# A change to a kernel

A Trainium2 kernel in raw Bass for eight cores. Each change is traced through the code before it is run; then its result is given, and at the end why.

## The inputs

From the reference program:

~~~python
D_MODEL = 2048
BATCH = 1
SEQ = 256
DEPTH = 1
D_MIX = D_MODEL
D_CONV = D_MIX // 2
CONV_GROUPS = 16
CONV_WIDTH = 3
D_MLSTM = D_MIX - D_CONV
MLSTM_HEADS = 4
MLSTM_HEAD_DIM = D_MLSTM // MLSTM_HEADS
MLSTM_CHUNK = 64
N_KEYS = 128
N_EXPERTS = N_KEYS * N_KEYS
PEER_HEADS = 8
PEER_TOPK = 16
D_KEY = 256
PEER_BLOCK = 128
EPS = 1e-6
D_IN_PROJ = 3 * D_CONV + 4 * D_MLSTM + 2 * MLSTM_HEADS
kernel_name = "hymba_conv_mlstm_peer_layer"
_drawn_inputs = setup_inputs
def setup_inputs(seed: int = 0) -> dict:
    key = jax.random.key(seed)
    ks = jax.random.split(key, 16)
    f32 = jnp.float32
    nrm = lambda k, shape, s: jax.random.normal(k, shape, f32) * s
    x = jax.random.normal(ks[0], (BATCH, SEQ, D_MODEL), f32)
    norm_mix_g = 1.0 + nrm(ks[1], (DEPTH, D_MODEL), 0.02)
    w_in = nrm(ks[2], (DEPTH, D_MODEL, D_IN_PROJ), D_MODEL ** -0.5)
    b_igate = nrm(ks[3], (DEPTH, MLSTM_HEADS), 0.1)
    b_fgate = jnp.linspace(3.0, 6.0, MLSTM_HEADS, dtype=f32)[None, :] + nrm(ks[4], (DEPTH, MLSTM_HEADS), 0.1)
    conv_w = nrm(ks[5], (DEPTH, CONV_WIDTH, D_CONV), CONV_WIDTH ** -0.5)
    mlstm_norm_g = 1.0 + nrm(ks[6], (DEPTH, D_MLSTM), 0.02)
    w_out = nrm(ks[7], (DEPTH, D_MIX, D_MODEL), D_MIX ** -0.5)
    norm_ffn_g = 1.0 + nrm(ks[8], (DEPTH, D_MODEL), 0.02)
    w_query = nrm(ks[9], (DEPTH, D_MODEL, PEER_HEADS * D_KEY), D_MODEL ** -0.5)
    sub_keys_1 = nrm(ks[10], (DEPTH, N_KEYS, D_KEY // 2), (D_KEY // 2) ** -0.5)
    sub_keys_2 = nrm(ks[11], (DEPTH, N_KEYS, D_KEY // 2), (D_KEY // 2) ** -0.5)
    expert_u = nrm(ks[12], (DEPTH, N_EXPERTS, D_MODEL), D_MODEL ** -0.5)
    expert_v = nrm(ks[13], (DEPTH, N_EXPERTS, D_MODEL), PEER_HEADS ** -0.5)
    norm_final_g = 1.0 + nrm(ks[14], (D_MODEL,), 0.02)
    return {"x": x, "norm_mix_g": norm_mix_g, "w_in": w_in, "b_igate": b_igate,
            "b_fgate": b_fgate, "conv_w": conv_w, "mlstm_norm_g": mlstm_norm_g,
            "w_out": w_out, "norm_ffn_g": norm_ffn_g, "w_query": w_query,
            "sub_keys_1": sub_keys_1, "sub_keys_2": sub_keys_2, "expert_u": expert_u,
            "expert_v": expert_v, "norm_final_g": norm_final_g}
def setup_inputs(seed=0):
    import zlib
    import numpy as np
    out = dict(_drawn_inputs(seed))
    spreads = {}
    factors = {'b_igate': 200.0, 'mlstm_norm_g': 11.384, 'norm_final_g': 21.516, 'norm_ffn_g': 11.915}
    for name, (base, spread) in spreads.items():
        noise = np.random.default_rng([zlib.crc32(name.encode()), seed]).standard_normal(out[name].shape)
        drawn = base * np.exp(spread * noise) if base else spread * noise
        out[name] = __import__('jax').numpy.asarray(drawn.astype(out[name].dtype))
    for name, factor in factors.items():
        out[name] = (out[name] * factor).astype(out[name].dtype)
    return out
~~~

## The kernel

This version passes the check below. Parts that the changes do not touch are left out, as marked.

~~~python
from contextlib import ExitStack
import concourse.bass as bass
from concourse import mybir
ALU = mybir.AluOpType
ACT = mybir.ActivationFunctionType
AX_X = mybir.AxisListType.X
F32 = mybir.dt.float32
U32 = mybir.dt.uint32
P = 128
CORES = 8
EPS = 1e-6
LOWEST = -3.4028234663852886e38
FAR = 1e30
EXP_FLOOR = -200.0
T, D = 256, 2048
OWN = T // CORES
C = D // P
UC = C // 2
NH, DH = 4, 256
DC, DM = 1024, 1024
NK, DK = 128, 128
PH, TOPK = 8, 16
HALF = TOPK // 2
BLOCK = D // 4
UW = 2048
MATRICES = (("q", 8), ("k", 8), ("cx", 8), ("cc", 8), ("v", 8), ("cb", 8), ("o", 8), ("out", 16),
            ("query0", 8), ("query1", 8))
FIRST = {}
WEIGHT_TILES = 0
for _name, _n in MATRICES:
    FIRST[_name] = WEIGHT_TILES
    WEIGHT_TILES += _n
SLOTS = 16
SHARES = 4
NAMED_BANKS = ((4, 7, 6, 4), (4, 5, 6, 7))
SPREAD_BANKS = (5, 7)
SMALL = {}
SMALL_W = 0
# ... lines 39 to 42 left out
def hybrid_layer(nc, x, small, gains, weights, expert_u, expert_v, out):
    with ExitStack() as ctx:
        def sb(name, shape, dt=F32):
            return ctx.enter_context(nc.sbuf_tensor(name, shape, dt))
        def sem(name):
            return ctx.enter_context(nc.semaphore(name))
# ... lines 49 to 51 left out
        work = sb("work", [P, 2 * D])
        gate_w = work[:, :].rearrange("p (g k m) -> p g k m", g=2, m=P)
        G = work[:, 0:D]
        GT = work[:, D:2 * D].rearrange("p (k m) -> p k m", m=P)
# ... lines 56 to 61 left out
        place = sb("place", [P, T])
        part = lambda name: smalls[:, SMALL[name]]
        same_token, iota16 = part("same_token"), place[:, 0:TOPK]
# ... lines 65 to 69 left out
        Z, E, LF, F_SUM, A, ONES, VALID = (rows[:, i, :] for i in range(7))
        SEEN_BIAS = rows[:, 3, :]
# ... lines 72 to 75 left out
        mixT = sb("mixT", [P, C, OWN])
        x1, xn2, u_nat = G[:, 0:BLOCK], G[:, BLOCK:2 * BLOCK], G[:, 3 * BLOCK:4 * BLOCK]
        xn2T = G[:, 2 * BLOCK:3 * BLOCK].rearrange("p (c m) -> p c m", m=P)
# ... lines 79 to 85 left out
        X_SQ, X_MS, X_ROOT, X_INV, X_TMP = (col(2 * i, 2) for i in range(5))
        M_MAX, F_OWN, M_T, LIMIT, NQ, DEN = (col(10 + i) for i in range(6))
        SQ, MS, ROOT, INV, TMP, WARM, EPS_COL, TOKEN_AHEAD = (col(16 + i) for i in range(8))
        area = x_nat[:, :, :].rearrange("p a d -> p (a d)")
        taken = [0]
        def after_window(words):
            taken[0] += words
            assert taken[0] <= 2 * D
            return area[:, taken[0] - words:taken[0]]
        pairs = lambda n: after_window(2 * n).rearrange("p (s n) -> p s n", s=2)
# ... lines 96 to 100 left out
        match = after_window(2 * TOPK * TOPK).rearrange("p (s k a) -> p s k a", s=2, a=TOPK)
        idx_f = pairs(TOPK)
        gate, dots, acts = pairs(TOPK), pairs(TOPK), pairs(TOPK)
        total = after_window(2)
        spread = after_window(2 * TOPK * OWN).rearrange("p (g k t) -> p g k t", g=2, t=OWN)
        idx, v_idx = sb("idx", [P, 2, TOPK], U32), sb("v_idx", [P, 2, TOPK], U32)
        unused = after_window(TOPK)
        own_spot, count = after_window(TOPK), after_window(TOPK * OWN)
        used = after_window(TOPK)
        nonzero = match.rearrange("p s k a -> p (s k a)").rearrange("p (k t) -> p k t", t=OWN)
        per_share = lambda: after_window(SHARES * TOPK).rearrange("p (r k) -> p r k", k=TOPK)
        four = lambda n: after_window(n * SHARES).rearrange("p (i r) -> p i r", r=SHARES)
        spot_i, spot_f, key, top_key = after_window(TOPK).bitcast(U32), after_window(TOPK), after_window(TOPK), after_window(HALF)
        share_key, share_i, share_acts, share = four(1), four(3).bitcast(U32), per_share(), four(1)
        alone, share_f, same_key = ([after_window(TOPK) for _ in range(3)], [four(3) for _ in range(3)],
                                    [per_share() for _ in range(3)])
        turned = sxT[:, :, :].rearrange("p k m -> p (k m)")
        named = (turned, work[:, D - TOPK:2 * D - TOPK])
        own_names, named_or_own = work[:, 2 * D - TOPK:2 * D], work[:, D - TOPK:2 * D]
        to_column = [t.rearrange("p (r n) -> p r n", r=SHARES) for t in (turned, work[:, D:2 * D], turned)]
        to_row = [rows[:, 2 * i:2 * i + 2, :].rearrange("p a t -> p (a t)").rearrange("p (r m) -> p r m", m=P)
                  for i in range(3)]
        products = [xnT[:, i * UC:(i + 1) * UC, :].rearrange("p k t -> p (k t)") for i in range(2)]
        ps = ctx.enter_context(nc.psum_tensor("ps", [P, 8, 512], F32))
        flat = ps[:, :, :].rearrange("p b n -> p (b n)")
# ... lines 126 to 157 left out
        s_done, s_copied, soft_in, soft_out, idx_ready, acts_ready, v_idx_ready, spread_ready = (
            sem("s_done"), sem("s_copied"), sem("soft_in"), sem("soft_out"), sem("idx_ready"), sem("acts_ready"),
            sem("v_idx_ready"), sem("spread_ready"))
        idx_named, names_copied, shares_found, routes_ready, shares_ready, main_ready, mixed = (
            sem("idx_named"), sem("names_copied"), sem("shares_found"), sem("routes_ready"), sem("shares_ready"),
            sem("main_ready"), sem("mixed"))
        spots_known = sem("spots_known")
        y_sum_done, y_root_done, out_ready = (
            sem("y_sum_done"), sem("y_root_done"), sem("out_ready"))
        def slot(n):
            return n % SLOTS
        def wait_landed(eng, n):
            if n < WEIGHT_TILES:
                eng.wait_ge(landed[slot(n)], 16 * (n // SLOTS + 1))
            else:
                eng.wait_ge(gathered[slot(n)], 16 * ((n - WEIGHT_TILES) // SLOTS + 1))
        def u_tile(g, k):
            return WEIGHT_TILES + TOPK * g + k
        def v_tile(g, k):
            return u_tile(g, k) + 2 * TOPK
        def last_of(name):
            return FIRST[name] + dict(MATRICES)[name]
        def free_slot(eng, n):
            before = n - SLOTS
            if before < 0:
                return
            if before < WEIGHT_TILES:
                eng.wait_ge(tile_used, before + 1)
                return
            m = before - WEIGHT_TILES
            if m < 2 * TOPK:
                eng.wait_ge(dotted, m + 1)
            else:
                eng.wait_ge(summed, m - 2 * TOPK + 1)
        with nc.Block() as block:
            @block.sync
            def _(sp):
                for a in range(2):
                    sp.dma_start(x_nat[:, a, :], x[a * P:(a + 1) * P, :]).then_inc(x_landed[a], 16)
                for n in range(WEIGHT_TILES):
                    free_slot(sp, n)
                    sp.dma_start(ring[:, slot(n), :], weights[n]).then_inc(landed[slot(n)], 16)
                sp.wait_ge(out_ready, 1)
                sp.dma_start(out[:, 0:T], x1[:, 0:T]).then_inc(out_stored, 16)
                sp.wait_ge(out_stored, 16)
                sp.wait_ge(rest_stored, 16)
            @block.gpsimd
            def _(pool):
                pool.memset(ident, 0.0).then_inc(constants, 1)
                pool.iota(place[:, :], [[1, T]], base=0, channel_multiplier=0,
                          allow_small_or_imprecise_dtypes=True).then_inc(constants, 1)
                pool.wait_ge(constants, 2)
                pool.affine_select(out=ident, in_=ident, compare_op=ALU.not_equal, fill=1.0, base=0,
                                   pattern=[[-1, P]], channel_multiplier=1).then_inc(constants, 1)
                pool.wait_ge(small_landed, 16)
                for g in range(2):
                    src = part("gate_w").rearrange("p (k n) -> p k n", k=C)[:, :, g * NH:(g + 1) * NH]
                    nc.gpsimd.tensor_copy(gate_w[:, g, :, :].rearrange("p k (h t) -> p k h t", h=NH),
                                          src.unsqueeze(3).broadcast_to([P, C, NH, OWN])).then_inc(gate_w_ready, 1)
                pool.wait_ge(sx_done, 4)
                pool.iota(own_spot, [[P, TOPK]], base=P, channel_multiplier=1,
                          allow_small_or_imprecise_dtypes=True).then_inc(spots_known, 1)
                pool.iota(count, [[1, TOPK * OWN]], base=0, channel_multiplier=0,
                          allow_small_or_imprecise_dtypes=True).then_inc(spots_known, 1)
                def routes(i):
                    pool.wait_ge(shares_found, i + 1)
                    pool.wait_ge(spots_known, 2)
                    for r in range(SHARES):
                        last = nc.gpsimd.tensor_scalar(to_row[i][:, r, :], place[:, 0:P], share_f[i][:, 1, r:r + 1], None, ALU.is_equal)
                    last.then_inc(routes_ready, 1)
                    for r in range(SHARES):
                        last = nc.gpsimd.tensor_scalar(to_column[i][:, r, :], count, share_f[i][:, 2, r:r + 1], None, ALU.is_equal)
                    last.then_inc(routes_ready, 1)
                for g in range(2):
                    for k in range(TOPK):
                        if g == 1 and k == HALF:
                            routes(1)
                        if k % HALF == 0:
                            pool.wait_ge(idx_ready, 2 * g + k // HALF + 1)
                        n = u_tile(g, k)
                        free_slot(pool, n)
                        pool.indirect_dma_start(
                            ring[:, slot(n), :], None, expert_u,
                            bass.IndirectOffsetOnAxis(ap=idx[:, g, k:k + 1], axis=0))\
                            .then_inc(gathered[slot(n)], 16)
                    if g == 1:
                        pool.wait_ge(mixed, 1)
                    routes(2 * g)
                for g in range(2):
                    pool.wait_ge(v_idx_ready, g + 1)
                    for k in range(TOPK):
                        n = v_tile(g, k)
                        free_slot(pool, n)
                        pool.indirect_dma_start(
                            ring[:, slot(n), :], None, expert_v,
                            bass.IndirectOffsetOnAxis(ap=v_idx[:, g, k:k + 1], axis=0),
                            bounds_check=NK * NK - 1, oob_is_err=False).then_inc(gathered[slot(n)], 16)
            @block.tensor
            def _(pe):
                def weight_tile(n):
                    wait_landed(pe, n)
                    return ring[:, slot(n), :]
                def project(name, lhs, groups, bank, after=None):
                    rows_of, width = P // groups, 1024 // groups
                    for i in range(8):
                        w = weight_tile(FIRST[name] + i)
                        for kk in range(2):
                            k = 2 * i + kk
                            for g in range(groups):
                                last = nc.tensor.matmul(
                                    ps[g * rows_of:(g + 1) * rows_of, bank, 0:width], lhs(k, g),
                                    w[:, kk * 1024 + g * width:kk * 1024 + (g + 1) * width],
                                    start=k == 0, stop=k == C - 1)
                        last.then_inc(tile_used, 1)
                        if after is not None and i in after:
                            after[i]()
                own = lambda k, g: xnT[:, k, T - OWN:T]
                own_and_before = lambda k, g: xnT[:, k, T - 64:T]
                pe.wait_ge(constants, 3)
# ... lines 277 to 307 left out
                def turn_G(j):
                    pe.wait_ge(G_copied, j + 1)
                    if j >= 2:
                        pe.wait_ge(GT_ready, j - 1)
                    for c in range(4):
                        last = nc.tensor.transpose(ps[:, 2 + j % 2, c * P:(c + 1) * P],
                                                   G[:, j * BLOCK + c * P:j * BLOCK + (c + 1) * P], ident)
                    last.then_inc(G_turned, 1)
# ... lines 316 to 374 left out
                for bank in (5, 7):
                    nc.tensor.matmul(ps[:, bank, 0:1], same_token, SQ, start=True, stop=True).then_inc(sum_done, 1)
                pe.wait_ge(xn2_ready, 1)
                for c in range(4):
# ... lines 379 to 383 left out
                last.then_inc(rep_done, 1)
                def name_quarter(g, i):
                    pe.wait_ge(idx_ready, 2 * g + i // 2 + 1)
                    bank = NAMED_BANKS[g][i]
                    for k in range(4):
                        last = nc.tensor.matmul(ps[:, bank, k * P:(k + 1) * P],
                                                idx_f[:, g, 4 * i + k:4 * i + k + 1].broadcast_to([P, P]), ident,
                                                start=True, stop=True)
                    last.then_inc(idx_named, 1)
                def name_first_half():
                    pe.wait_ge(s_copied, 1)
                    name_quarter(0, 0)
                    name_quarter(0, 1)
                def name_second_half():
                    name_quarter(0, 2)
                    pe.wait_ge(names_copied, 1)
                    name_quarter(0, 3)
                pe.wait_ge(xn2T_ready, 1)
                for g in range(2):
                    project(f"query{g}", lambda k, h: xn2T[:, k % 4, k // 4 * OWN:(k // 4 + 1) * OWN], NH, 4 + g,
                            after=({}, {4: name_first_half, 5: name_second_half})[g])
                    pe.wait_ge(q_copied, g + 2)
                    for c in range(2):
                        last = nc.tensor.transpose(ps[:, 4 + g, T + c * P:T + (c + 1) * P],
# ... lines 408 to 411 left out
                        last = nc.tensor.matmul(ps[:, 7 - g, s * NK:(s + 1) * NK], qT[:, s, :], keys[:, s, :],
                                                start=True, stop=True)
                    last.then_inc(s_done, 1)
                pe.wait_ge(names_copied, 4)
                pe.wait_ge(s_copied, 2)
                for i in range(4):
                    name_quarter(1, i)
                pe.wait_ge(names_copied, 5)
                nc.tensor.matmul(ps[:, 4, :], ident, x1, start=True, stop=False, skip_group_check=True)
                def main_part(g, start, stop):
                    pe.wait_ge(main_ready, g + 1)
                    return nc.tensor.matmul(ps[:, SPREAD_BANKS[g], :], ident,
                                            spread[:, g, :, :].rearrange("p k t -> p (k t)"), start=start, stop=stop,
                                            skip_group_check=True)
                def shared_part(i, start, stop):
                    pe.wait_ge(shares_ready, i + 1)
                    for r in range(SHARES):
                        last = nc.tensor.matmul(ps[:, SPREAD_BANKS[(i + 1) // 2], :], to_row[i][:, r, :], to_column[i][:, r, :],
                                                start=start and r == 0, stop=stop and r == SHARES - 1,
                                                skip_group_check=True)
                    return last
                pe.wait_ge(names_copied, 8)
                main_part(0, True, False)
                shared_part(0, False, True).then_inc(mixed, 1)
                shared_part(1, True, False)
                for g in range(2):
                    pe.wait_ge(spread_ready, g + 1)
                    for k in range(TOPK):
                        if g == 0 and k == 4:
                            shared_part(2, False, False)
                            main_part(1, False, True).then_inc(mixed, 1)
                        v = weight_tile(v_tile(g, k))
                        for b in range(4):
# ... lines 445 to 449 left out
                for bank in (5, 7):
                    nc.tensor.matmul(ps[:, bank, 0:1], same_token, SQ, start=True, stop=True).then_inc(y_sum_done, 1)
            @block.scalar
            def _(act):
# ... lines 454 to 501 left out
                act.wait_ge(tile_used, last_of("cb"))
                nc.scalar.activation(cb_sb, ps[:, 1, 0:T], ACT.Copy).then_inc(cb_copied, 1)
                act.wait_ge(tile_used, last_of("o"))
                nc.scalar.activation(sig_o, ps[:, 3, 0:DH], ACT.Sigmoid).then_inc(o_ready, 1)
# ... lines 506 to 508 left out
                nc.scalar.activation(xn2, x1, ACT.Square, accum_out=SQ).then_inc(squared, 1)
                act.wait_ge(sum_done, 1)
                nc.scalar.activation(ROOT, ps[:, 5, 0:1], ACT.Sqrt, scale=1.0 / D, bias=EPS_COL).then_inc(root_done, 1)
                for g in range(2):
                    act.wait_ge(tile_used, last_of(f"query{g}"))
                    nc.scalar.activation(q_sb[:, :], ps[:, 4 + g, 0:T], ACT.Copy).then_inc(q_copied, 1)
                    act.wait_ge(s_done, g + 1)
                    nc.scalar.activation(scores[:, :, :].rearrange("p s n -> p (s n)"), ps[:, 7 - g, 0:2 * NK], ACT.Copy)\
                        .then_inc(s_copied, 1)
                    act.wait_ge(soft_in, g + 1)
                    nc.scalar.activation(gate[:, g, :], gate[:, g, :], ACT.Exp).then_inc(soft_out, 1)
                    for i in range(4):
                        act.wait_ge(idx_named, 4 * g + i + 1)
                        nc.scalar.activation(named[g][:, i * BLOCK:(i + 1) * BLOCK], ps[:, NAMED_BANKS[g][i], :], ACT.Copy)\
                            .then_inc(names_copied, 1)
                for g in range(2):
                    act.wait_ge(dotted, TOPK * (g + 1))
                    nc.scalar.activation(acts[:, g, :], dots[:, g, :], ACT.Gelu).then_inc(acts_ready, 1)
                    act.wait_ge(mixed, g + 1)
                    nc.scalar.activation(spread[:, g, :, :].rearrange("p k t -> p (k t)"), ps[:, SPREAD_BANKS[g], :], ACT.Copy)\
                        .then_inc(spread_ready, 1)
                nc.scalar.activation(WARM, WARM, ACT.Sqrt)
                act.wait_ge(summed, 2 * TOPK)
                nc.scalar.activation(xn2, ps[:, 4, :], ACT.Square, accum_out=SQ).then_inc(squared, 1)
                act.wait_ge(y_sum_done, 1)
                nc.scalar.activation(ROOT, ps[:, 5, 0:1], ACT.Sqrt, scale=1.0 / D, bias=EPS_COL).then_inc(y_root_done, 1)
                act.wait_ge(out_ready, 2)
                act.dma_start(out[:, T:], x1[:, T:]).then_inc(rest_stored, 16)
            @block.vector
            def _(dve):
                steps = [0]
                def chain(ins):
                    steps[0] += 1
                    ins.then_inc(dve_step, 1)
                    dve.wait_ge(dve_step, steps[0])
                def inverse_root(ms, root, inv, tmp):
                    chain(nc.vector.reciprocal(inv, root))
                    chain(nc.vector.scalar_tensor_tensor(out=tmp, in0=inv, scalar=-0.5, in1=inv, op0=ALU.mult, op1=ALU.mult))
                    chain(nc.vector.tensor_tensor(tmp, tmp, ms, ALU.mult))
                    chain(nc.vector.scalar_tensor_tensor(out=inv, in0=tmp, scalar=1.5, in1=inv, op0=ALU.add, op1=ALU.mult))
# ... lines 549 to 612 left out
                def tap(w, dst):
                    return nc.vector.tensor_tensor(dst, uT[:, :, 30 + w:30 + w + OWN],
                                                   taps[:, w, :].unsqueeze(2).broadcast_to([P, 8, OWN]), ALU.mult)
# ... lines 616 to 639 left out
                def inverse_root_of_mean(summed_up, rooted):
                    dve.wait_ge(summed_up, 2)
                    chain(nc.vector.tensor_scalar(MS, ps[:, 7, 0:1], 1.0 / D, EPS, ALU.mult, ALU.add))
                    dve.wait_ge(rooted, 1)
                    chain(nc.vector.reciprocal(INV, ROOT))
                    chain(nc.vector.scalar_tensor_tensor(out=TMP, in0=INV, scalar=MS, in1=INV, op0=ALU.mult, op1=ALU.mult))
                    chain(nc.vector.tensor_scalar(TMP, TMP, -0.5, 1.5, ALU.mult, ALU.add))
# ... lines 647 to 655 left out
                def top8(groups):
                    for src, values, places, _ in groups:
                        last = nc.vector.max(values[:, 0:HALF], src)
                    chain(last)
                    for src, values, places, _ in groups:
                        last = nc.vector.max_index(places[:, 0:HALF], values[:, 0:HALF], src)
                    return last
                def next8(groups):
                    for src, values, _, spare in groups:
                        last = nc.vector.match_replace(spare, values[:, 0:HALF], src, LOWEST)
                    chain(last)
                    for _, values, _, spare in groups:
                        last = nc.vector.max(values[:, HALF:], spare)
                    chain(last)
                    for _, values, places, spare in groups:
                        last = nc.vector.max_index(places[:, HALF:], values[:, HALF:], spare)
                    return last
# ... lines 673 to 686 left out
                def query_turned(g):
                    dve.wait_ge(q_turned, g + 2)
                    nc.vector.tensor_copy(qT[:, :, :].rearrange("p c m -> p (c m)"), ps[:, 4 + g, T:2 * T])\
                        .then_inc(qT_ready, 1)
                def choose(g):
                    dve.wait_ge(s_copied, g + 1)
                    by_key = [(scores[:, s, :], top_v[:, s, :], top_i[:, s, :], left[:, s, 0:NK]) for s in range(2)]
                    chain(top8(by_key))
                    chain(next8(by_key))
                    chain(nc.vector.tensor_tensor(cand.rearrange("p (a b) -> p a b", b=TOPK),
                                                  top_v[:, 0, :].unsqueeze(2).broadcast_to([P, TOPK, TOPK]),
                                                  top_v[:, 1, :].unsqueeze(1).broadcast_to([P, TOPK, TOPK]), ALU.add))
                    nc.vector.tensor_copy(top_f, top_i)
                    by_pair = [(cand, best_v, best_i, left[:, 0, :])]
                    chain(top8(by_pair))
                    experts_of(g, 0)
                    chain(next8(by_pair))
                    experts_of(g, 1)
                    nc.vector.tensor_scalar(gate[:, g, :], best_v[:, :], best_v[:, 0:1], None, ALU.subtract)\
                        .then_inc(soft_in, 1)
                    dve.wait_ge(soft_out, g + 1)
                    chain(nc.vector.tensor_reduce(total[:, g:g + 1], gate[:, g, :], AX_X, ALU.add))
                    chain(nc.vector.reciprocal(total[:, g:g + 1], total[:, g:g + 1]))
                    chain(nc.vector.tensor_scalar(gate[:, g, :], gate[:, g, :], total[:, g:g + 1], None, ALU.mult))
                def dot(g, k):
                    n = u_tile(g, k)
                    done = TOPK * g + k
                    if done >= 2:
                        dve.wait_ge(dotted, done - 1)
                    wait_landed(dve, n)
                    u = ring[:, slot(n), :]
                    nc.vector.scalar_tensor_tensor(out=products[k % 2], in0=u, scalar=1.0, in1=x_rep, op0=ALU.mult, op1=ALU.mult,
                                                   accum_out=dots[:, g, k:k + 1]).then_inc(dotted, 1)
                def find_shares(i):
                    dve.wait_ge(names_copied, (4, 8, 8)[i])
                    table = (named[0], named_or_own, named[1])[i]
                    for half in (slice(0, HALF), slice(HALF, TOPK)):
                        last = nc.vector.max_index(spot_i[:, half], idx_f[:, i // 2, half], table)
                    chain(last)
                    chain(nc.vector.tensor_scalar(spot_f, spot_i, float(P), None, ALU.add))
                    if i != 1:
                        dve.wait_ge(spots_known, 1)
                        chain(nc.vector.tensor_tensor(key, spot_f, own_spot, ALU.not_equal))
                        chain(nc.vector.tensor_tensor(key, key, spot_f, ALU.mult))
                    else:
                        chain(nc.vector.scalar_tensor_tensor(out=key, in0=spot_f, scalar=float(P + TOPK * P),
                                                             in1=spot_f, op0=ALU.is_lt, op1=ALU.mult))
                        chain(nc.vector.tensor_tensor(key, key, alone[0], ALU.mult))
                    chain(nc.vector.max(top_key, key))
                    chain(nc.vector.tensor_scalar(share_key[:, 0, :], top_key[:, 0:SHARES], 0.5, None, ALU.max))
                    nc.vector.tensor_scalar(alone[i], key, share_key[:, 0, SHARES - 1:SHARES], None, ALU.is_lt)
                    nc.vector.tensor_tensor(same_key[i], key.unsqueeze(1).broadcast_to([P, SHARES, TOPK]),
                                            share_key[:, 0, :].unsqueeze(2).broadcast_to([P, SHARES, TOPK]), ALU.is_equal)
                    chain(nc.vector.tensor_copy(share_i[:, 2, :], share_key[:, 0, :]))
                    nc.vector.tensor_scalar(share_i[:, 0, :], share_i[:, 2, :], 7, None, ALU.logical_shift_right)
                    chain(nc.vector.tensor_scalar(share_i[:, 1, :], share_i[:, 2, :], P - 1, None, ALU.bitwise_and))
                    chain(nc.vector.tensor_copy(share_f[i][:, 0:2, :], share_i[:, 0:2, :]))
                    nc.vector.tensor_scalar(share_f[i][:, 2, :], share_f[i][:, 0, :], float(OWN), TOKEN_AHEAD, ALU.mult, ALU.add)\
                        .then_inc(shares_found, 1)
                def give_shares(i):
                    chain(nc.vector.tensor_tensor(share_acts, same_key[i],
                                                  acts[:, i // 2, :].unsqueeze(1).broadcast_to([P, SHARES, TOPK]), ALU.mult))
                    chain(nc.vector.tensor_reduce(share[:, 0, :], share_acts, AX_X, ALU.add))
                    dve.wait_ge(routes_ready, 2 * (i + 1))
                    nc.vector.tensor_tensor(to_row[i], to_row[i], share[:, 0, :].unsqueeze(2).broadcast_to([P, SHARES, P]),
                                            ALU.mult).then_inc(shares_ready, 1)
                def weigh(g):
                    dve.wait_ge(acts_ready, g + 1)
                    chain(nc.vector.tensor_tensor(acts[:, g, :], acts[:, g, :], gate[:, g, :], ALU.mult))
                    lists = ((0, 1), (2,))[g]
                    for i in lists:
                        give_shares(i)
                    for i in lists:
                        chain(nc.vector.tensor_tensor(acts[:, g, :], acts[:, g, :], alone[i], ALU.mult))
                    nc.vector.tensor_tensor(spread[:, g, :, :], acts[:, g, :].unsqueeze(2).broadcast_to([P, TOPK, OWN]),
                                            same_token[:, 0:OWN].unsqueeze(1).broadcast_to([P, TOPK, OWN]), ALU.mult)\
                        .then_inc(main_ready, 1)
                def pick_rows(g):
                    dve.wait_ge(spread_ready, g + 1)
                    chain(nc.vector.tensor_scalar(nonzero, spread[:, g, :, :], 0.0, None, ALU.not_equal))
                    chain(nc.vector.tensor_reduce(used, nonzero, AX_X, ALU.max))
                    chain(nc.vector.tensor_scalar(unused, used, 0.0, float(NK * NK), ALU.is_equal, ALU.mult))
                    nc.vector.tensor_tensor(v_idx[:, g, :], unused, idx[:, g, :], ALU.add).then_inc(v_idx_ready, 1)
                query_turned(0)
                choose(0)
                nc.vector.tensor_copy(own_names, idx_f[:, 0, :])
                chain(nc.vector.scalar_tensor_tensor(out=cand[:, 0:OWN], in0=place[:, 0:OWN], scalar=-float(OWN),
                                                     in1=same_token[:, 0:OWN], op0=ALU.add, op1=ALU.mult))
                chain(nc.vector.tensor_reduce(TOKEN_AHEAD, cand[:, 0:OWN], AX_X, ALU.add))
                find_shares(0)
                query_turned(1)
                choose(1)
                dve.wait_ge(rep_done, 1)
                for k in range(4):
                    dot(0, k)
                find_shares(1)
                find_shares(2)
                for k in range(4, TOPK):
                    dot(0, k)
                dot(1, 0)
                weigh(0)
                dot(1, 1)
                dot(1, 2)
                pick_rows(0)
                for k in range(3, TOPK):
                    dot(1, k)
                weigh(1)
                pick_rows(1)
                dve.wait_ge(squared, 2)
                chain(nc.vector.tensor_tensor(x1, ps[:, 4, :], g_final[:, :], ALU.mult))
                inverse_root_of_mean(y_sum_done, y_root_done)
                for half in (slice(0, T), slice(T, 2 * T)):
                    nc.vector.tensor_scalar(x1[:, half], x1[:, half], INV, TMP, ALU.mult, ALU.mult).then_inc(out_ready, 1)
def build_program():
    nc = bass.Bass("TRN2", target_bir_lowering=False)
    dram = lambda name, shape, kind="ExternalInput": nc.dram_tensor(name, shape, F32, kind=kind).ap()
    hybrid_layer(nc, dram("x_window", (T, D)), dram("small", (P, SMALL_W)), dram("gains", (4, 2 * BLOCK + P)),
                 dram("weights", (WEIGHT_TILES, P, UW)), dram("expert_u", (NK * NK, D)), dram("expert_v", (NK * NK, D)),
                 dram("out", (P, BLOCK), "ExternalOutput"))
    return nc
# ... lines 807 to 812 left out
    def two_chunks(w):
        return w.reshape(8, 2, P, 1024).transpose(0, 2, 1, 3).reshape(8, P, UW)
# ... lines 815 to 848 left out
~~~

## The check

Each version is built for the chip and then run in the instruction-level simulator with its race detector on. The run must end, and the outputs must be finite and agree with the reference within bounds. A version can fail by a data race, a semaphore race, a deadlock, NaN or inf, wrong values, a read of memory that it has not written, or a refusal by the build. The simulator fills memory that was never written with NaN and refuses most reads of bytes that still belong to an earlier tile.

## Change 1, to the kernel above

~~~diff
--- before.py
+++ after.py
@@ -32,7 +32,8 @@
     WEIGHT_TILES += _n
 SLOTS = 16
 SHARES = 4
-NAMED_BANKS = ((4, 7, 6, 4), (4, 5, 6, 7))
+NAMED_BANKS = (4, 7, 5, 6)
+COUNT_BANK = 6
 SPREAD_BANKS = (5, 7)
 SMALL = {}
 SMALL_W = 0
@@ -104,10 +105,9 @@
         total = after_window(2)
         spread = after_window(2 * TOPK * OWN).rearrange("p (g k t) -> p g k t", g=2, t=OWN)
         idx, v_idx = sb("idx", [P, 2, TOPK], U32), sb("v_idx", [P, 2, TOPK], U32)
-        unused = after_window(TOPK)
+        unused, sharers, kept = after_window(TOPK), after_window(TOPK), after_window(TOPK)
         own_spot, count = after_window(TOPK), after_window(TOPK * OWN)
-        used = after_window(TOPK)
-        nonzero = match.rearrange("p s k a -> p (s k a)").rearrange("p (k t) -> p k t", t=OWN)
+        beyond = pairs(TOPK)
         per_share = lambda: after_window(SHARES * TOPK).rearrange("p (r k) -> p r k", k=TOPK)
         four = lambda n: after_window(n * SHARES).rearrange("p (i r) -> p i r", r=SHARES)
         spot_i, spot_f, key, top_key = after_window(TOPK).bitcast(U32), after_window(TOPK), after_window(TOPK), after_window(HALF)
@@ -119,7 +119,7 @@
         own_names, named_or_own = work[:, 2 * D - TOPK:2 * D], work[:, D - TOPK:2 * D]
         to_column = [t.rearrange("p (r n) -> p r n", r=SHARES) for t in (turned, work[:, D:2 * D], turned)]
         to_row = [rows[:, 2 * i:2 * i + 2, :].rearrange("p a t -> p (a t)").rearrange("p (r m) -> p r m", m=P)
-                  for i in range(3)]
+                  for i in range(2)] + [mixT[:, :, :].rearrange("p c t -> p (c t)").rearrange("p (r m) -> p r m", m=P)]
         products = [xnT[:, i * UC:(i + 1) * UC, :].rearrange("p k t -> p (k t)") for i in range(2)]
         ps = ctx.enter_context(nc.psum_tensor("ps", [P, 8, 512], F32))
         flat = ps[:, :, :].rearrange("p b n -> p (b n)")
@@ -161,7 +161,8 @@
         idx_named, names_copied, shares_found, routes_ready, shares_ready, main_ready, mixed = (
             sem("idx_named"), sem("names_copied"), sem("shares_found"), sem("routes_ready"), sem("shares_ready"),
             sem("main_ready"), sem("mixed"))
-        spots_known = sem("spots_known")
+        spots_known, counted, beyond_ready, apart_ready = (
+            sem("spots_known"), sem("counted"), sem("beyond_ready"), sem("apart_ready"))
         y_sum_done, y_root_done, out_ready = (
             sem("y_sum_done"), sem("y_root_done"), sem("out_ready"))
         def slot(n):
@@ -219,19 +220,9 @@
                           allow_small_or_imprecise_dtypes=True).then_inc(spots_known, 1)
                 pool.iota(count, [[1, TOPK * OWN]], base=0, channel_multiplier=0,
                           allow_small_or_imprecise_dtypes=True).then_inc(spots_known, 1)
-                def routes(i):
-                    pool.wait_ge(shares_found, i + 1)
-                    pool.wait_ge(spots_known, 2)
-                    for r in range(SHARES):
-                        last = nc.gpsimd.tensor_scalar(to_row[i][:, r, :], place[:, 0:P], share_f[i][:, 1, r:r + 1], None, ALU.is_equal)
-                    last.then_inc(routes_ready, 1)
-                    for r in range(SHARES):
-                        last = nc.gpsimd.tensor_scalar(to_column[i][:, r, :], count, share_f[i][:, 2, r:r + 1], None, ALU.is_equal)
-                    last.then_inc(routes_ready, 1)
+                wait_landed(pool, FIRST["query1"] + 5)
                 for g in range(2):
                     for k in range(TOPK):
-                        if g == 1 and k == HALF:
-                            routes(1)
                         if k % HALF == 0:
                             pool.wait_ge(idx_ready, 2 * g + k // HALF + 1)
                         n = u_tile(g, k)
@@ -240,9 +231,6 @@
                             ring[:, slot(n), :], None, expert_u,
                             bass.IndirectOffsetOnAxis(ap=idx[:, g, k:k + 1], axis=0))\
                             .then_inc(gathered[slot(n)], 16)
-                    if g == 1:
-                        pool.wait_ge(mixed, 1)
-                    routes(2 * g)
                 for g in range(2):
                     pool.wait_ge(v_idx_ready, g + 1)
                     for k in range(TOPK):
@@ -257,7 +245,7 @@
                 def weight_tile(n):
                     wait_landed(pe, n)
                     return ring[:, slot(n), :]
-                def project(name, lhs, groups, bank, after=None):
+                def project(name, lhs, groups, bank):
                     rows_of, width = P // groups, 1024 // groups
                     for i in range(8):
                         w = weight_tile(FIRST[name] + i)
@@ -269,8 +257,6 @@
                                     w[:, kk * 1024 + g * width:kk * 1024 + (g + 1) * width],
                                     start=k == 0, stop=k == C - 1)
                         last.then_inc(tile_used, 1)
-                        if after is not None and i in after:
-                            after[i]()
                 own = lambda k, g: xnT[:, k, T - OWN:T]
                 own_and_before = lambda k, g: xnT[:, k, T - 64:T]
                 pe.wait_ge(constants, 3)
@@ -384,24 +370,16 @@
                 last.then_inc(rep_done, 1)
                 def name_quarter(g, i):
                     pe.wait_ge(idx_ready, 2 * g + i // 2 + 1)
-                    bank = NAMED_BANKS[g][i]
+                    if g == 1:
+                        pe.wait_ge(names_copied, i + 1)
                     for k in range(4):
-                        last = nc.tensor.matmul(ps[:, bank, k * P:(k + 1) * P],
+                        last = nc.tensor.matmul(ps[:, NAMED_BANKS[i], k * P:(k + 1) * P],
                                                 idx_f[:, g, 4 * i + k:4 * i + k + 1].broadcast_to([P, P]), ident,
                                                 start=True, stop=True)
                     last.then_inc(idx_named, 1)
-                def name_first_half():
-                    pe.wait_ge(s_copied, 1)
-                    name_quarter(0, 0)
-                    name_quarter(0, 1)
-                def name_second_half():
-                    name_quarter(0, 2)
-                    pe.wait_ge(names_copied, 1)
-                    name_quarter(0, 3)
                 pe.wait_ge(xn2T_ready, 1)
                 for g in range(2):
-                    project(f"query{g}", lambda k, h: xn2T[:, k % 4, k // 4 * OWN:(k // 4 + 1) * OWN], NH, 4 + g,
-                            after=({}, {4: name_first_half, 5: name_second_half})[g])
+                    project(f"query{g}", lambda k, h: xn2T[:, k % 4, k // 4 * OWN:(k // 4 + 1) * OWN], NH, 4 + g)
                     pe.wait_ge(q_copied, g + 2)
                     for c in range(2):
                         last = nc.tensor.transpose(ps[:, 4 + g, T + c * P:T + (c + 1) * P],
@@ -412,10 +390,10 @@
                         last = nc.tensor.matmul(ps[:, 7 - g, s * NK:(s + 1) * NK], qT[:, s, :], keys[:, s, :],
                                                 start=True, stop=True)
                     last.then_inc(s_done, 1)
-                pe.wait_ge(names_copied, 4)
                 pe.wait_ge(s_copied, 2)
-                for i in range(4):
-                    name_quarter(1, i)
+                for g in range(2):
+                    for i in range(4):
+                        name_quarter(g, i)
                 pe.wait_ge(names_copied, 5)
                 nc.tensor.matmul(ps[:, 4, :], ident, x1, start=True, stop=False, skip_group_check=True)
                 def main_part(g, start, stop):
@@ -430,14 +408,25 @@
                                                 start=start and r == 0, stop=stop and r == SHARES - 1,
                                                 skip_group_check=True)
                     return last
+                def count_sharers(i, start, stop):
+                    pe.wait_ge(routes_ready, i + 1)
+                    for r in range(SHARES):
+                        last = nc.tensor.matmul(ps[:, COUNT_BANK, :], to_row[i][:, r, :], to_column[i][:, r, :],
+                                                start=start and r == 0, stop=stop and r == SHARES - 1,
+                                                skip_group_check=True)
+                    last.then_inc(counted, 1)
                 pe.wait_ge(names_copied, 8)
+                count_sharers(0, True, True)
+                pe.wait_ge(beyond_ready, 1)
+                count_sharers(1, True, False)
                 main_part(0, True, False)
                 shared_part(0, False, True).then_inc(mixed, 1)
                 shared_part(1, True, False)
+                count_sharers(2, False, True)
                 for g in range(2):
                     pe.wait_ge(spread_ready, g + 1)
                     for k in range(TOPK):
-                        if g == 0 and k == 4:
+                        if g == 0 and k == HALF:
                             shared_part(2, False, False)
                             main_part(1, False, True).then_inc(mixed, 1)
                         v = weight_tile(v_tile(g, k))
@@ -509,24 +498,44 @@
                 nc.scalar.activation(xn2, x1, ACT.Square, accum_out=SQ).then_inc(squared, 1)
                 act.wait_ge(sum_done, 1)
                 nc.scalar.activation(ROOT, ps[:, 5, 0:1], ACT.Sqrt, scale=1.0 / D, bias=EPS_COL).then_inc(root_done, 1)
+                def copy_names(g):
+                    for i in range(4):
+                        act.wait_ge(idx_named, 4 * g + i + 1)
+                        nc.scalar.activation(named[g][:, i * BLOCK:(i + 1) * BLOCK], ps[:, NAMED_BANKS[i], :], ACT.Copy)\
+                            .then_inc(names_copied, 1)
+                def routes(i):
+                    act.wait_ge(shares_found, (1, 3, 3)[i])
+                    act.wait_ge(spots_known, 2)
+                    for r in range(SHARES):
+                        nc.scalar.activation(to_row[i][:, r, :], place[:, 0:P], ACT.Abs,
+                                             bias=share_f[i][:, 1, r:r + 1]).then_inc(apart_ready, 1)
+                        nc.scalar.activation(to_column[i][:, r, :], count, ACT.Abs,
+                                             bias=share_f[i][:, 2, r:r + 1]).then_inc(apart_ready, 1)
+                    act.wait_ge(apart_ready, 2 * SHARES * (i + 1))
+                    nc.scalar.activation(to_row[i], to_row[i], ACT.Relu, scale=-1.0, bias=ONES[:, 0:1])
+                    nc.scalar.activation(to_column[i], to_column[i], ACT.Relu, scale=-1.0, bias=ONES[:, 0:1])\
+                        .then_inc(routes_ready, 1)
                 for g in range(2):
                     act.wait_ge(tile_used, last_of(f"query{g}"))
                     nc.scalar.activation(q_sb[:, :], ps[:, 4 + g, 0:T], ACT.Copy).then_inc(q_copied, 1)
                     act.wait_ge(s_done, g + 1)
                     nc.scalar.activation(scores[:, :, :].rearrange("p s n -> p (s n)"), ps[:, 7 - g, 0:2 * NK], ACT.Copy)\
                         .then_inc(s_copied, 1)
+                    if g == 1:
+                        copy_names(0)
                     act.wait_ge(soft_in, g + 1)
                     nc.scalar.activation(gate[:, g, :], gate[:, g, :], ACT.Exp).then_inc(soft_out, 1)
-                    for i in range(4):
-                        act.wait_ge(idx_named, 4 * g + i + 1)
-                        nc.scalar.activation(named[g][:, i * BLOCK:(i + 1) * BLOCK], ps[:, NAMED_BANKS[g][i], :], ACT.Copy)\
-                            .then_inc(names_copied, 1)
+                copy_names(1)
+                routes(0)
+                routes(1)
                 for g in range(2):
                     act.wait_ge(dotted, TOPK * (g + 1))
                     nc.scalar.activation(acts[:, g, :], dots[:, g, :], ACT.Gelu).then_inc(acts_ready, 1)
                     act.wait_ge(mixed, g + 1)
                     nc.scalar.activation(spread[:, g, :, :].rearrange("p k t -> p (k t)"), ps[:, SPREAD_BANKS[g], :], ACT.Copy)\
                         .then_inc(spread_ready, 1)
+                    if g == 0:
+                        routes(2)
                 nc.scalar.activation(WARM, WARM, ACT.Sqrt)
                 act.wait_ge(summed, 2 * TOPK)
                 nc.scalar.activation(xn2, ps[:, 4, :], ACT.Square, accum_out=SQ).then_inc(squared, 1)
@@ -740,58 +749,67 @@
                     chain(nc.vector.tensor_copy(share_i[:, 2, :], share_key[:, 0, :]))
                     nc.vector.tensor_scalar(share_i[:, 0, :], share_i[:, 2, :], 7, None, ALU.logical_shift_right)
                     chain(nc.vector.tensor_scalar(share_i[:, 1, :], share_i[:, 2, :], P - 1, None, ALU.bitwise_and))
-                    chain(nc.vector.tensor_copy(share_f[i][:, 0:2, :], share_i[:, 0:2, :]))
-                    nc.vector.tensor_scalar(share_f[i][:, 2, :], share_f[i][:, 0, :], float(OWN), TOKEN_AHEAD, ALU.mult, ALU.add)\
+                    chain(nc.vector.tensor_scalar(share_f[i][:, 0:2, :], share_i[:, 0:2, :], -1.0, None, ALU.mult))
+                    nc.vector.tensor_scalar(share_f[i][:, 2, :], share_f[i][:, 0, :], float(OWN), TOKEN_AHEAD, ALU.mult, ALU.subtract)\
                         .then_inc(shares_found, 1)
                 def give_shares(i):
                     chain(nc.vector.tensor_tensor(share_acts, same_key[i],
                                                   acts[:, i // 2, :].unsqueeze(1).broadcast_to([P, SHARES, TOPK]), ALU.mult))
                     chain(nc.vector.tensor_reduce(share[:, 0, :], share_acts, AX_X, ALU.add))
-                    dve.wait_ge(routes_ready, 2 * (i + 1))
+                    dve.wait_ge(counted, i + 1)
                     nc.vector.tensor_tensor(to_row[i], to_row[i], share[:, 0, :].unsqueeze(2).broadcast_to([P, SHARES, P]),
                                             ALU.mult).then_inc(shares_ready, 1)
+                def look_beyond(g):
+                    dve.wait_ge(counted, (1, 3)[g])
+                    chain(nc.vector.tensor_reduce(sharers, ps[:, COUNT_BANK, :].rearrange("p (k t) -> p k t", t=OWN), AX_X, ALU.max))
+                    nc.vector.tensor_scalar(beyond[:, g, :], sharers, 0.0, float(NK * NK), ALU.is_equal, ALU.mult)\
+                        .then_inc(beyond_ready, 1)
                 def weigh(g):
+                    lists = ((0, 1), (2,))[g]
                     dve.wait_ge(acts_ready, g + 1)
                     chain(nc.vector.tensor_tensor(acts[:, g, :], acts[:, g, :], gate[:, g, :], ALU.mult))
-                    lists = ((0, 1), (2,))[g]
+                    of = acts[:, g, :]
+                    for i in lists:
+                        chain(nc.vector.tensor_tensor(kept, of, alone[i], ALU.mult))
+                        of = kept
+                    chain(nc.vector.scalar_tensor_tensor(out=unused, in0=kept, scalar=0.0, in1=beyond[:, g, :],
+                                                         op0=ALU.is_equal, op1=ALU.mult))
+                    nc.vector.tensor_tensor(v_idx[:, g, :], unused, idx[:, g, :], ALU.add).then_inc(v_idx_ready, 1)
+                    nc.vector.tensor_tensor(spread[:, g, :, :], kept.unsqueeze(2).broadcast_to([P, TOPK, OWN]),
+                                            same_token[:, 0:OWN].unsqueeze(1).broadcast_to([P, TOPK, OWN]), ALU.mult)\
+                        .then_inc(main_ready, 1)
                     for i in lists:
                         give_shares(i)
-                    for i in lists:
-                        chain(nc.vector.tensor_tensor(acts[:, g, :], acts[:, g, :], alone[i], ALU.mult))
-                    nc.vector.tensor_tensor(spread[:, g, :, :], acts[:, g, :].unsqueeze(2).broadcast_to([P, TOPK, OWN]),
-                                            same_token[:, 0:OWN].unsqueeze(1).broadcast_to([P, TOPK, OWN]), ALU.mult)\
-                        .then_inc(main_ready, 1)
-                def pick_rows(g):
-                    dve.wait_ge(spread_ready, g + 1)
-                    chain(nc.vector.tensor_scalar(nonzero, spread[:, g, :, :], 0.0, None, ALU.not_equal))
-                    chain(nc.vector.tensor_reduce(used, nonzero, AX_X, ALU.max))
-                    chain(nc.vector.tensor_scalar(unused, used, 0.0, float(NK * NK), ALU.is_equal, ALU.mult))
-                    nc.vector.tensor_tensor(v_idx[:, g, :], unused, idx[:, g, :], ALU.add).then_inc(v_idx_ready, 1)
                 query_turned(0)
                 choose(0)
                 nc.vector.tensor_copy(own_names, idx_f[:, 0, :])
                 chain(nc.vector.scalar_tensor_tensor(out=cand[:, 0:OWN], in0=place[:, 0:OWN], scalar=-float(OWN),
                                                      in1=same_token[:, 0:OWN], op0=ALU.add, op1=ALU.mult))
                 chain(nc.vector.tensor_reduce(TOKEN_AHEAD, cand[:, 0:OWN], AX_X, ALU.add))
-                find_shares(0)
                 query_turned(1)
                 choose(1)
                 dve.wait_ge(rep_done, 1)
-                for k in range(4):
+                dot(0, 0)
+                find_shares(0)
+                dot(0, 1)
+                dot(0, 2)
+                find_shares(1)
+                for k in range(3, 7):
                     dot(0, k)
-                find_shares(1)
                 find_shares(2)
-                for k in range(4, TOPK):
+                for k in range(7, 12):
+                    dot(0, k)
+                look_beyond(0)
+                for k in range(12, TOPK):
                     dot(0, k)
                 dot(1, 0)
                 weigh(0)
-                dot(1, 1)
-                dot(1, 2)
-                pick_rows(0)
-                for k in range(3, TOPK):
+                for k in range(1, 12):
+                    dot(1, k)
+                look_beyond(1)
+                for k in range(12, TOPK):
                     dot(1, k)
                 weigh(1)
-                pick_rows(1)
                 dve.wait_ge(squared, 2)
                 chain(nc.vector.tensor_tensor(x1, ps[:, 4, :], g_final[:, :], ALU.mult))
                 inverse_root_of_mean(y_sum_done, y_root_done)
~~~

### Trace

1. The hunks in order.
   - `NAMED_BANKS` becomes one list (4, 7, 5, 6); `COUNT_BANK` = 6 is new.
   - In the window area, `sharers`, `kept` and `beyond` are added; `used` and `nonzero` go.
   - `to_row[2]` moves from rows 4:6 to `mixT`.
   - New semaphores: `counted`, `beyond_ready`, `apart_ready`.
   - Pool loses `routes` and its `mixed` wait, and gains `wait_landed(pool, FIRST["query1"] + 5)`.
   - PE loses `after`. It names both groups after query1, adds `count_sharers` into bank 6, and moves the second mix from k=4 to k=8.
   - ACT gains `copy_names` and `routes` (Abs, then Relu).
   - DVE negates `share_f`, waits on `counted`, adds `look_beyond`, rewrites `weigh`, drops `pick_rows` and reorders the dots.

2. Space and shapes. The area grows by 32 − 16 + 32 = 48 words. Printed allocations from `match` onward go from 2642 to 2690 of 4096. The lines before `match` are left out, so the assert's total cannot be formed; growth is small. `mixT` is 16·32 = 512 words, viewed as 4 × 128, as `to_row` needs.

3. Pool wait. `WEIGHT_TILES` is 88 and query1 starts at 80, so tile 85 sits in slot 5 and waits for 16·6 = 96. Tiles 5, 21, 37, 53, 69, 85 give exactly 96. Weight loads do not depend on Pool, so this is met. Gather 88 waits `tile_used` 73, gather 103 waits 88, gather 104 waits `dotted` 1: unchanged.

4. Naming banks. Is any bank still being read when PE names group 0? Query outputs use banks 4 and 5, scores banks 7 and 6. `pe.wait_ge(s_copied, 2)` follows both ACT score copies; ACT's q copies come before them in its FIFO queue. DVE's reads of turned q in banks 4 and 5 feed `qT`, from which the scores were made; the exact `qT_ready` wait is among left-out lines, but the diff does not alter those lines. Group 1, quarter i, waits `names_copied` i+1, the copy of the same bank. Bank 4 is restarted with `x1` after `names_copied` 5, its second copy. No conflict.

5. Could naming deadlock? ACT at g=1 does `s_copied` 2, then `copy_names(0)`, needing `idx_named` 1..4. PE produces these from `idx_ready` 1 and 2, set by `choose(0)`. DVE's `choose(1)` gives `idx_ready` 3, 4 and `soft_in` 2 with no need of names. ACT does Exp and `copy_names(1)`. Names reach 8, so the chain runs through.

6. Are the named tables overwritten too early? `to_column[0]` is `named[0]`; `routes(0)` waits `shares_found` 1, after the only reader, `find_shares(0)`. `to_column[1]` covers `named[1]` and `own_names`; `routes(1)` waits 3, after `find_shares(1)` and `(2)`. `routes(2)` rewrites `turned` and follows `mixed` 1, which the last matmul of `shared_part(0)` raises; PE completes matmuls in order, so `count_sharers(0)` and `shared_part(0)` have read it. `mixT`'s projection reads precede the query work on PE.

7. One-hot values. `share_f[0]` = −(k+1) and `share_f[1]` = −row. `TOKEN_AHEAD` = t − 32, so `share_f[2]` = −32(k+1) − (t−32) = −(32k+t). Abs of count plus that is 0 only at 32k+t, and Relu(1 − distance) gives 1 there and 0 at every other integer. An absent share, 0.5 becoming integer 0, has bias 32 − t, at least 1, so every distance is at least 1 and Relu gives 0. Correct.

8. Operands of the ACT work. `place` was finished before Pool passed `constants` 2, hence before `spots_known` 2. `bias=ONES[:, 0:1]` reads row 5: is it overwritten? The lists now take rows 0:2 and 2:4, and the third went to `mixT`, so row 5 survives. The line filling `ONES` is left out. The in-place Relu follows `apart_ready` 8, 16, 24, matching eight Abs increments per call. The row Relu has no increment, but ACT is strict FIFO by the Trainium skill's PSUM page, so the column Relu's `routes_ready` follows it. Scale and per-partition bias are legal by its ScalarE page.

9. Bank 6 by hand. `count_sharers(0)` follows `names_copied` 8 and `routes_ready` 1, and sets `counted` 1. `look_beyond(0)` reads, then raises `beyond_ready` 1, and only then does PE run `count_sharers(1, True, False)`. `count_sharers(2, False, True)` adds to it; no start enters bank 6 between. `look_beyond(1)` waits `counted` 3, and no printed write to bank 6 follows. Per the skill's PSUM page, a first-matmul flag clears one bank's bits only, so starts in 5 and 7 leave 6 alone. The value tiles' matmul lines are left out and unchanged.

10. Cycle test. DVE: dots 0..11, `look_beyond(0)` on `counted` 1, dots to 16 plus one, then `weigh(0)`. `acts_ready` 1 needs `dotted` 16, already issued; ACT's preceding `routes(1)` needs `shares_found` 3, which came before dot 7. `weigh(0)` raises `main_ready` 1 and then waits `counted` 1 and 2; count 1 needs only `beyond_ready` 1. PE mixes list 0, sets `mixed` 1, waits `shares_ready` 2, then `routes_ready` 3. ACT copies spread 0 and runs `routes(2)` without needing list 2's count. `look_beyond(1)` after dot(1,11) gets 3. It closes.

11. Move to k=8. Value tiles 120..127 need `dotted` 17..24 and `v_idx_ready` 1. `shared_part(2)` then needs `weigh(1)`, which needs all 32 dots and `counted` 3. Those dots need u tiles 104..119, freed by `dotted` 1..16. No wait on `summed` enters. Tile 136 waits `summed` 1 on Pool only.

12. Does `give_shares` overwrite `to_row` under a reader? Its wait `counted` i+1 follows both ACT's writes and PE's counting read. `shares_ready` then orders `shared_part`.

13. Row choice. List 0 lands in bank 5, lists 1 and 2 in bank 7; counts 0 and 1+2 match groups 0 and 1. `beyond` is 16384 where the count maximum is 0; `unused` keeps that only where `kept` is 0. A skipped row therefore has a zero coefficient, and old ring data is finite. A counted row may be fetched with zero weight, harmlessly. Shares still use `acts` before `alone`, as formerly.

14. DVE hazards. Each `kept` step and `unused` is chained before use. `sharers` is chained. `beyond` is not, but chained instructions behind it on DVE finish before `weigh` reads it, DVE being strict FIFO. `TOKEN_AHEAD` was chained before `choose(1)` reuses `cand`.

15. Forecast: nothing printed fails. The riskiest new access is ACT rewriting `turned` in `routes(2)`, closed by `act.wait_ge(mixed, g + 1)`; next is bank 6's second count, closed by `pe.wait_ge(beyond_ready, 1)`. Remaining doubt is in left-out lines: the fill of `ONES` and the area total.

Verdict before the run: it passes the check (chance of passing: 87 in 100).

### Result

The version passed the check. It also gave the right result on a Trainium2 chip.

## Why change 1 passed

A near version failed with a data race:

~~~text
RaceCondition: Single-core race (core 0)
READ(work) without proper synchronization with prior op WRITE(work) which is Activation instruction #70, but this READ is only synchronized with Activation instructions through #50.
Prior Instruction I-1671 : ACT Activation out=[dt.float32@work_set+2048:[[4096, 128], [1, 2048]]] in=[dt.float32@work_set+2048:[[4096, 128], [1, 2048]], dt.float32@rows_set+1280:[[1792, 128], [1, 1]], -1, 0] func=ActivationFunctionType.Relu  update:S[routes_ready]++1
Current Instruction I-2068 : DVE MaxIndex out=[dt.uint32@x_nat_set+3522:[[4096, 128], [1, 8]]] in=[dt.float32@x_nat_set+1776:[[4096, 128], [1, 8]], dt.float32@work_set+2032:[[4096, 128], [1, 2048]]] 
~~~

From that version to this one:

~~~diff
--- before.py
+++ after.py
@@ -120,5 +120,5 @@
         to_column = [t.rearrange("p (r n) -> p r n", r=SHARES) for t in (turned, work[:, D:2 * D], turned)]
         to_row = [rows[:, 2 * i:2 * i + 2, :].rearrange("p a t -> p (a t)").rearrange("p (r m) -> p r m", m=P)
-                  for i in range(3)]
+                  for i in range(2)] + [mixT[:, :, :].rearrange("p c t -> p (c t)").rearrange("p (r m) -> p r m", m=P)]
         products = [xnT[:, i * UC:(i + 1) * UC, :].rearrange("p k t -> p (k t)") for i in range(2)]
         ps = ctx.enter_context(nc.psum_tensor("ps", [P, 8, 512], F32))
@@ -505,5 +505,5 @@
                             .then_inc(names_copied, 1)
                 def routes(i):
-                    act.wait_ge(shares_found, i + 1)
+                    act.wait_ge(shares_found, (1, 3, 3)[i])
                     act.wait_ge(spots_known, 2)
                     for r in range(SHARES):
~~~

The easiest place to break was `routes(1)` on ACT. It fills `to_column[1]`, which is `work[:, D:2 * D]`, columns 2048 to 4095. `named[1]` is `work[:, D - TOPK:2 * D - TOPK]`, columns 2032 to 4079, and `own_names` is the last 16. DVE still needs those names in `find_shares(1)` and again in `find_shares(2)`.

The line that keeps it right is `act.wait_ge(shares_found, (1, 3, 3)[i])`. `shares_found` reaches 3 only at the end of `find_shares(2)`, and `routes(1)` may then overwrite the names.

The near version waited `i + 1`, so 2 for `routes(1)`. That covers `find_shares(1)` but not `find_shares(2)`. Its message names the pair: the ACT Relu at `work_set+2048` with the `routes_ready` update, and a DVE `MaxIndex` reading 2048 columns from `work_set+2032`. That length is `named[1]`; `named_or_own` would have 2064. The sought values at `x_nat_set+1776` are `idx_f[:, 1, 0:8]`: in the printed allocations `spot_i`, here at 3522, begins 1746 words after them. `find_shares(2)` alone uses `named[1]` as its table.

The other line that differs moves `to_row[2]` off rows 4:6, where `routes(2)` would overwrite `ONES`, the Relu's bias. That is a separate fault, which this message does not report.

The rule, from the code and the message: a buffer's next writer must be ordered behind its last reader, here by a count that covers it; its own list's turn need not cover it.

The trace in hindsight. The forecast was right. Step 6 decided it: it put `routes(1)` behind `shares_found` 3, the line that the near version lacks.

Step 10 is false in one clause: "count 1 needs only `beyond_ready` 1". `count_sharers(1, True, False)` also waits `routes_ready` 2. That closes too, because `routes(1)` stands before ACT's first Gelu and needs, besides `apart_ready` 16 from ACT's own Abs instructions, only `shares_found` 3 and `spots_known` 2, both met without `weigh(0)`.

Step 3 is too broad in "Weight loads do not depend on Pool": they wait `tile_used` from PE, and PE waits Pool's `constants` 3. Its conclusion stands, since Pool raises that before the new wait. Step 6's "covers `named[1]`" is also loose: columns 2032 to 2047 of `named[1]` lie outside `to_column[1]`, and the overlap of the rest is what matters.

The other numbers recount: 2642 and 2690 words, 96 for tile 85, `dotted` 17 to 24.

Steps 4, 6 and 8 rested partly on left-out lines: the `qT_ready` wait, the `mixT` reads and the fill of `ONES`. The pass settles for this run the doubts on `ONES` and the area total that step 15 left open.

To carry over. When work that overwrites a shared scratch buffer moves to another engine, list every later reader of those columns, under every alias, and check that the writer's wait value counts the last of them.
